# A change to a kernel

A Trainium2 kernel in raw Bass. Each change is traced through the code before it is run; then its result is given, and at the end why.

## The inputs

From the reference program:

~~~python
D_MODEL = 1024
BATCH = 1
SEQ = 256
DEPTH = 2
DEC_BATCH = 1
DEC_SEQ = 32
PAST_LEN = 256
CHUNK = 64
D_RNN = D_MODEL
RNN_BLOCKS = 16
RNN_BW = D_RNN // RNN_BLOCKS
CONV_W = 4
RG_C = 8.0
HEAD_DIM = 64
N_Q_HEADS = D_MODEL // HEAD_DIM
N_KV_HEADS = 2
GQA = N_Q_HEADS // N_KV_HEADS
WINDOW = 128
WIN_CHUNKS = WINDOW // CHUNK
ROPE_THETA = 10000.0
N_EXPERTS = 64
TOP_K = 8
N_GROUPS = 8
TOPK_GROUPS = 4
D_EXPERT = 256
D_SHARED = 256
ROUTED_SCALE = 2.5
MOE_BLOCK = 128
DN_ALPHA = (2 * DEPTH) ** 0.25
DN_BETA = (8 * DEPTH) ** -0.25
LN_EPS = 1e-5
Q_OFF = D_RNN
K_OFF = Q_OFF + N_Q_HEADS * HEAD_DIM
V_OFF = K_OFF + N_KV_HEADS * HEAD_DIM
GR_OFF = V_OFF + N_KV_HEADS * HEAD_DIM
GA_OFF = GR_OFF + D_MODEL
IN_COLS = GA_OFF + D_MODEL
kernel_name = 'hawk_swa_moe_streaming_step'
~~~

The reference program's inputs, by name, type and shape:

~~~text
x_prompt: float32 [1, 256, 1024]
x_sample: float32 [1, 32, 1024]
cache_k: float32 [2, 1, 128, 2, 64]
cache_v: float32 [2, 1, 128, 2, 64]
state_h: float32 [2, 1, 1024]
state_conv: float32 [2, 1, 3, 1024]
w_in: float32 [2, 1024, 4352]
conv_w: float32 [2, 4, 1024]
conv_b: float32 [2, 1024]
w_a: float32 [2, 16, 64, 64]
b_a: float32 [2, 1024]
w_x: float32 [2, 16, 64, 64]
b_x: float32 [2, 1024]
a_param: float32 [2, 1024]
sinks: float32 [2, 16]
w_br_rnn: float32 [2, 1024, 1024]
w_br_attn: float32 [2, 1024, 1024]
w_out: float32 [2, 1024, 1024]
ln1_g: float32 [2, 1024]
ln1_b: float32 [2, 1024]
w_router: float32 [2, 1024, 64]
e_bias: float32 [2, 64]
w1: float32 [2, 64, 1024, 256]
w3: float32 [2, 64, 1024, 256]
w2: float32 [2, 64, 256, 1024]
ws1: float32 [2, 1024, 256]
ws3: float32 [2, 1024, 256]
ws2: float32 [2, 256, 1024]
ln2_g: float32 [2, 1024]
ln2_b: float32 [2, 1024]
~~~

## The kernel

This version passes the check below. Parts that the changes do not touch are left out, as marked.

~~~python
from contextlib import ExitStack
import concourse.bass as bass
from concourse import mybir
F32 = mybir.dt.float32
F32R = mybir.dt.float32r
I32 = mybir.dt.int32
ALU = mybir.AluOpType
ACT = mybir.ActivationFunctionType
AX_X = mybir.AxisListType.X
P = 128
D = 1024
KC = D // P
TP, TS = 256, 32
T = TP + TS
TOK = [(0, 128), (128, 128), (256, 32)]
NT = len(TOK)
# ... lines 17 to 35 left out
CAP = 64
SWAP = (0, 1, 5, 6)
FILL = (0, 1, 4, 5, 6, 7, 2, 3)
QUAD = 4
NQUAD = NE // QUAD
MAX_ROUNDS = -(-T // CAP)
# ... lines 42 to 44 left out
V_CW, V_CB, V_BA, V_BX, V_AP, V_G1, V_B1, V_G2, V_B2, V_H0, V_CS = 0, 4, 5, 6, 7, 8, 9, 10, 11, 12, 13
NV = 16
CONSTS = dict(ident=P, upper=P, ones=P, mask=3 * P, cos=T, sin=T, iota=QUAD * CAP, pads=4, thr=MAX_ROUNDS - 1, valid=NT, blank=NT)
# ... lines 48 to 54 left out
Z_RNN, Z_K, Z_V, Z_QL, Z_GATE, Z_OUT, Z_FILL1, Z_SH2, Z_FILL2, Z_N = 0, 8, 9, 10, 34, 50, 58, 66, 74, 82
Z_DEEP = 6
Z_HALF = Z_N // 2
Z_FIRST = KC // 2
PIECES = ([("in", 256 * j) for j in range(4)] + [("in", K_OFF)] + [("in", Q_OFF + 256 * j) for j in range(4)]
          + [("in", GR_OFF + 256 * j) for j in range(8)]
          + [(n, 256 * j) for j in range(4) for n in ("br_rnn", "br_attn")]
          + [("out", 256 * j) for j in range(4)] + [("router", 0), ("s1", 0), ("s3", 0), ("s2", 0)])
ND = len(PIECES)
D_IN, D_KV, D_Q, D_G, D_BR, D_OUT, D_ROUTER = 0, 4, 5, 9, 17, 25, 29
RING = 3
SPLIT = list(range(D_IN + 1, D_KV)) + list(range(D_Q, D_G)) + list(range(D_G + 4, D_ROUTER))
# ... lines 67 to 85 left out
def z_count(L, i):
    return Z_FIRST + L * Z_HALF + i // 2
def build(nc, inp, out, depth, alpha):
    with ExitStack() as ctx:
        def sb(name, shape, dt=F32, scope=ctx):
            return scope.enter_context(nc.sbuf_tensor(name, shape, dt))
# ... lines 92 to 100 left out
        parts_r = low_place("parts", [P, QUAD * 3 * KC * DE])
        experts = sb("experts", [P, QUAD, 3, KC * DE])
        dense_lo = low_place("dense_lo", [P, RING, KC * 256])
        dense = sb("dense", [P, RING, KC * 256])
        xT = sb("xT", [P, KC, T])
# ... lines 106 to 115 left out
        fold = sb("fold", [P, NE])
        stats_of = sb("stats_of", [P, NT, 2, 6])
        mv = sb("mv", [P, NT, 2])
        gate = sb("gate", [P, NT, NE])
        rank = sb("rank", [P, NT, NE])
        rounds = sb("rounds", [P, 2], I32)
        small = sb("small", [P, 4, depth, KC])
        st_rows = sb("st_rows", [P, P])
        k_rows = sb("k_rows", [P, 2, P])
        s1 = ExitStack()
        B1 = sb("B1", [P, KC, XC], scope=s1)
        B3 = sb("B3", [P, KC, XC], scope=s1)
        o_lo = low_place("o_lo", [P, KC, T])
        qT = sb("qT", [P, KC, T], scope=s1)
        s1a = ExitStack()
        wax = sb("wax", [P, 2, KC, P], scope=s1a)
        s1a.close()
        S = sb("S", [P, 2, 2, 3 * P], scope=s1)
        PTa = sb("PTa", [P, 2, 2, 3 * P], scope=s1)
        kT = sb("kT", [P, T], scope=s1)
        v = sb("v", [P, NT, NKV * HD], scope=s1)
        tmp = sb("tmp", [P, 2, U], scope=s1)
        rot = tmp[:, :, 0:T]
        st = sb("st", [P, 8, KC], scope=s1)
        ats = sb("ats", [P, 2, 5, 4], scope=s1)
        m_lo = low_place("m_lo", [P, KC, T])
        B4 = sb("B4", [P, KC, XC], scope=s1)
        h_lo = low_place("h_lo", [P, KC, T])
        B2 = sb("B2", [P, KC, XC], scope=s1)
        s1.close()
        B1f, B2f, B3f, B4f = (b[:, :, :].rearrange("p c t -> p (c t)") for b in (B1, B2, B3, B4))
        gr_s = B1f[:, 0:KC * T].rearrange("p (c t) -> p c t", c=KC)
        ga_s = B3f[:, 0:KC * T].rearrange("p (c t) -> p c t", c=KC)
        hT = B2f[:, 0:KC * T].rearrange("p (c t) -> p c t", c=KC)
        mT = B4f[:, 0:KC * T].rearrange("p (c t) -> p c t", c=KC)
        yP = hT
        u_, a_, gx_, gl_ = (f[:, 0:KC * U].rearrange("p (c t) -> p c t", c=KC) for f in (B2f, B2f, B3f, B4f))
        uF, aF, gxF, glF = (f[:, 0:KC * U] for f in (B2f, B2f, B3f, B4f))
# ... lines 154 to 164 stand in the diff
        hidT = sb("hidT", [P, ME, 2 * CAP], scope=s2)
        s2b = ExitStack()
        rt = sb("rt", [P, NT, NE], scope=s2b)
        rt2 = sb("rt2", [P, NT, NE], scope=s2b)
        m8 = sb("m8", [P, NT, NG, 8], scope=s2b)
        gsp = sb("gsp", [P, NT, 12], scope=s2b)
        gs2 = sb("gs2", [P, NT, 12], scope=s2b)
        g8 = sb("g8", [P, NT, 8], scope=s2b)
        gm = sb("gm", [P, NT, NG], scope=s2b)
        t8 = sb("t8", [P, NT, 8], scope=s2b)
        sel = sb("sel", [P, NT, NE], scope=s2b)
        score = sb("score", [P, NT, NE], scope=s2b)
        tr = sb("tr", [P, NT, 8], scope=s2b)
        rs = sb("rs", [P, 8], scope=s2b)
        hs = sb("hs", [P, ME, T], scope=s2b)
        s2b.close()
        yh = sb("yh", [P, 2, D], F32R, scope=s2)
        yl = sb("yl", [P, 2, D], F32R, scope=s2)
        gsl = sb("gsl", [P, 2], scope=s2)
        ffT = sb("ffT", [P, KC, T], scope=s2)
        s2.close()
        lgT = ffT[:, 0, :]
        raw = B1f[:, 0:2 * depth * P].rearrange("p (k l c) -> p k l c", k=2, l=depth)
        parts = parts_r[:, 6 * KC * DE:12 * KC * DE]
        _w, _t = KC * 256, KC * T
        whi = parts[:, 0:2 * _w].rearrange("p (b x) -> p b x", b=2)
        o_hi, m_hi, h_hi = (parts[:, 2 * _w + j * _t:2 * _w + (j + 1) * _t].rearrange("p (c t) -> p c t", c=KC) for j in range(3))
        x_hi, x_lo = o_hi, m_hi
        last_g, last_b = dense[:, 0, 0:D], dense[:, 1, 0:D]
        kS = experts[:, QUAD // 2:QUAD, :, :].rearrange("p e j x -> p (e j x)")[:, 2 * _w + 3 * _t:2 * _w + 3 * _t + T]
        as_f = lambda x: x.bitcast(F32)
        ident_in = sem("ident_in")
        consts_in = sem("consts_in")
        vectors_in = sem("vectors_in")
        cached_in = sem("cached_in")
        x_in = sem("x_in")
        rows_ready = sem("rows_ready")
        rows_kept = sem("rows_kept")
# ... lines 203 to 212 left out
        w13_in = [sem(f"w13_in{e}") for e in range(QUAD)]
        w2_in = [sem(f"w2_in{e}") for e in range(QUAD)]
        wax_zero = sem("wax_zero")
        wax_in = sem("wax_in")
        z_ready = [sem(f"z_ready{b}") for b in range(2)]
        z_free = [sem(f"z_free{b}") for b in range(2)]
# ... lines 219 to 260 left out
        tok_act = sem("tok_act")
# ... lines 262 to 266 left out
        xh_ready = sem("xh_ready")
        xl_ready = sem("xl_ready")
# ... lines 269 to 281 left out
        og_ready = sem("og_ready")
# ... lines 283 to 292 left out
        ohT_full = sem("ohT_full")
# ... lines 294 to 299 left out
        def wait_piece_used(eng, L, d):
            kind, at = PIECES[d]
            if d < D_KV:
                i = Z_RNN + 2 * d + 1
# ... lines 304 to 320 left out
            eng.wait_ge(z_ready[i % 2], z_count(L, i) + 1)
# ... lines 322 to 324 left out
        def _(sp):
            sp.dma_start(cst[:, 0:P], inp["consts"][:, 0:P]).then_inc(ident_in, 16)
            xp = inp["x_prompt"].rearrange("b (t p) d -> p (b t) d", p=P)
            sp.dma_start(tok[:, 0:2, :], xp).then_inc(x_in, 16)
            sp.dma_start(tok[0:TS, 2, :], inp["x_sample"].rearrange("b t d -> (b t) d")).then_inc(x_in, 16)
            sp.dma_start(cst[:, P:NCONST], inp["consts"][:, P:NCONST]).then_inc(consts_in, 16)
            def load_piece(L, d):
# ... lines 332 to 338 left out
                elif L > 0:
                    sp.wait_ge(z_ready[1], Z_FIRST + L * Z_HALF - (Z_N - Z_SH2 - KC) // 2)
# ... lines 341 to 343 left out
                elif kind == "s2":
# ... lines 345 to 349 left out
            def load_w13(L, i, es):
                for e in es:
                    at = L * NE + i * QUAD + e
# ... lines 353 to 355 left out
            def load_w2(L, i, u):
                for e in (2 * u, 2 * u + 1):
                    at = L * NE + i * QUAD + e
# ... lines 359 to 386 left out
            for t in range(NT - 1):
                sp.wait_ge(y_rows, t + 1)
                sp.dma_start(yp[t], tok[:, t, :]).then_inc(y_stored, 16)
            sp.wait_ge(y_rows, NT)
            sp.dma_start(out["y_sample"].rearrange("b t d -> (b t) d"), tok[0:TS, 2, :]).then_inc(y_stored, 16)
            sp.wait_ge(y_stored, NT * 16)
        @block.gpsimd
        def _(pool):
# ... lines 395 to 401 left out
            for L in range(depth):
                for b in range(2):
                    pool.wait_ge(z_free[b], Z_FIRST + L * Z_HALF)
# ... lines 405 to 412 left out
                pool.wait_ge(z_free[Z_V % 2], z_count(L, Z_V) + 1)
# ... lines 414 to 431 left out
            for b in range(2):
                pool.wait_ge(z_ready[b], z_count(depth - 1, Z_SH2 + KC))
# ... lines 434 to 437 left out
        def _(pe):
            mm, transpose = nc.tensor.matmul, nc.tensor.transpose
            def bank_of(L, i):
                if Z_DEEP <= i < Z_GATE:
                    pe.wait_ge(z_free[i % 2], z_count(L, i - Z_DEEP) + 1)
                elif i >= Z_GATE:
                    pe.wait_ge(z_free[i % 2], z_count(L, i))
                return ps[:, z_bank(i), :]
            def over_features(bank, d, col, rhs, n):
                w = dense[:, d % RING, :].rearrange("p (k c) -> p k c", k=KC)
                for k in range(KC):
                    last = mm(bank[:, 0:n], w[:, k, col:col + P], rhs(k), start=k == 0, stop=k == KC - 1)
                return last
# ... lines 451 to 465 left out
            def fill_xT(wait):
                wait(0)
                wait(1)
                for c in range(KC):
                    for t, (at, n) in enumerate(TOK[:-1]):
                        transpose(ps[:, FILL[c], at:at + n], tok[0:n, t, c * P:c * P + P], ident[0:n, 0:n])
                at, n = TOK[-1]
                for c in range(KC):
                    transpose(ps[:, FILL[c], at:at + n], tok[0:n, NT - 1, c * P:c * P + P], ident[0:n, 0:n])\
                        .then_inc(z_ready[c % 2], 1)
            def turn_chunk(src, t, c):
                at, n = TOK[t]
                return transpose(ps[0:n, 2 + 2 * t + c // 4, c % 4 * P:c % 4 * P + P], src[:, c, at:at + n], ident)
            def to_tokens(src):
                for t in range(NT):
                    for h in range(2):
                        for c in range(4 * h, 4 * h + 4):
                            last = turn_chunk(src, t, c)
                        last.then_inc(tok_ps, 1)
            def keep_clock(bank, n):
                for _ in range(n):
                    mm(ps[:, bank, :], ident, cst[:, 0:512], start=True, stop=True)
            for s in (w13_done, w2_done, c_full, ohT_full, hid_turned, xg_full):
                pe.sem_inc(s, FREE)
            pe.wait_ge(ident_in, 16)
            pe.wait_ge(x_in, 32)
            fill_xT(lambda c: None)
            pe.wait_ge(vectors_in, VECTOR_DMAS * 16)
            pe.wait_ge(cached_in, CACHED_DMAS * 16)
            for b in range(2):
                pe.wait_ge(z_free[b], Z_FIRST)
            for l in range(depth):
                transpose(ps[:, 6, l * P:l * P + P], raw[:, 0, l, :], ident)
                last = transpose(ps[:, 7, l * P:l * P + P], raw[:, 1, l, :], ident)
            last.then_inc(rows_ready, 1)
            pe.wait_ge(consts_in, 16)
            done = pe.alloc_register("quads_done")
            rounds_reg = pe.alloc_register("rounds")
# ... lines 504 to 516 stand in the diff
                piece(L, D_KV)
                over_features(bank_of(L, Z_K), D_KV, 0, xk, T).then_inc(z_ready[Z_K % 2], 1)
                bank = bank_of(L, Z_V)
                w = dense[:, D_KV % RING, :].rearrange("p (k c) -> p k c", k=KC)
                for t, (at, n) in enumerate(TOK):
                    for k in range(KC):
                        last = mm(bank[0:n, t * P:t * P + P], xT[:, k, at:at + n], w[:, k, P:2 * P], start=k == 0, stop=k == KC - 1)
                last.then_inc(z_ready[Z_V % 2], 1)
                pe.wait_ge(wax_in, (L + 1) * 64)
                for c in range(KC):
                    i = z_q(c)
                    over_parts(L, bank_of(L, i), D_Q + c // 2, c % 2 * P, x_hi, x_lo).then_inc(z_ready[i % 2], 1)
                    pe.wait_ge(u_ready, L * KC + c + 1)
                    for j in range(2):
                        i = z_lru(c, j)
                        mm(bank_of(L, i)[:, 0:U], wax[:, j, c, :], u_[:, c, :], start=True, stop=True).then_inc(z_ready[i % 2], 1)
                for b in range(2):
                    pe.wait_ge(z_free[b], z_count(L, Z_GATE))
                def gate_chunks(ms):
                    for m in ms:
                        if m >= KC:
                            over_parts(L, bank_of(L, Z_GATE + m), D_G + m // 2, m % 2 * P, x_hi, x_lo).then_inc(z_ready[m % 2], 1)
                            continue
                        if m % 2 == 0:
                            piece(L, D_G + m // 2)
                        over_features(bank_of(L, Z_GATE + m), D_G + m // 2, m % 2 * P, xk, T).then_inc(z_ready[m % 2], 1)
                def pair_scores(c):
                    if c == 0:
                        pe.wait_ge(s_exp, L * (KC + 1) + 1)
                    else:
                        pe.wait_ge(s_masked, L * KC + c)
                    for h in range(2):
                        lo, hi = h * HD, h * HD + HD
                        keys = kT if h == c // 4 else kS
                        mm(ps[:, 2 + h, 0:TP], qT[lo:hi, c, P:TP], keys[lo:hi, 0:TP], start=True, stop=True)
                        last = mm(ps[:, 2 + h, TP:TP + P], qT[lo:hi, c, 0:P], keys[lo:hi, 0:P], start=True, stop=True)
                    last.then_inc(s_scores, 1)
                pe.wait_ge(q_ready, L * (KC + 1) + KC + 1)
# ... lines 555 to 577 left out
                pe.wait_ge(z_free[Z_V % 2], z_count(L, Z_V) + 1)
# ... lines 579 to 631 left out
                for m in range(KC):
                    ready = (lambda k: pe.wait_ge(m_lo_ready, L * KC + k + 1)) if m == 0 else None
                    over_parts(L, bank_of(L, Z_OUT + m), D_OUT + m // 2, m % 2 * P, m_hi, m_lo, ready).then_inc(z_ready[m % 2], 1)
# ... lines 635 to 640 left out
                for c in range(4, KC):
                    pe.wait_ge(z_free[c % 2], z_count(L, Z_OUT + c) + 1)
# ... lines 643 to 646 left out
                for b in range(2):
                    pe.wait_ge(z_free[b], z_count(L, Z_OUT + KC))
                keep_clock(0, 5)
                pe.wait_ge(tok_act, (2 * L + 1) * NT)
                pe.wait_ge(tok_dve, 2 * L + 1)
                fill_xT(lambda c: bank_of(L, Z_FILL1 + c))
                piece(L, D_ROUTER)
                w = dense[:, D_ROUTER % RING, 0:KC * NE].rearrange("p (k c) -> p k c", k=KC)
                for k in range(KC):
                    pe.wait_ge(z_free[k % 2], z_count(L, Z_FILL1 + k) + 1)
                    last = mm(ps[k % 2 * NE:(k % 2 + 1) * NE, 0, 0:T], w[:, k, :], xT[:, k, :], start=k < 2, stop=k >= KC - 2)
# ... lines 658 to 662 left out
                def shared_up(j):
                    piece(L, D_ROUTER + 1 + j)
                    for m in range(ME):
                        last = over_features(ps[:, 4 + 2 * j + m, :], D_ROUTER + 1 + j, m * P, xk, T)
# ... lines 667 to 676 left out
                def shared_down():
# ... lines 678 to 681 left out
                    for c in range(KC):
                        bank = bank_of(L, Z_SH2 + c)
                        for m in range(ME):
                            last = mm(bank[:, 0:T], w[:, m, c * P:c * P + P], hs[:, m, :], start=m == 0, stop=m == ME - 1)
                        last.then_inc(z_ready[c % 2], 1)
                    for b in range(2):
                        pe.wait_ge(z_free[b], z_count(L, Z_SH2 + KC))
                def gather(n, added, js=range(4)):
                    pe.wait_ge(oh_ready, n + 1)
                    pe.wait_ge(c_added, FREE + added * KC)
                    for j in js:
                        for k in (2 * j, 2 * j + 1):
                            o = ps[:, SWAP[j], k % 2 * 256:k % 2 * 256 + 256]
                            x = slice(k * P, k * P + P)
                            if k == 0:
                                pe.wait_ge(xh_ready, (L + 1) * NT)
                                pe.wait_ge(xl_ready, (L + 1) * NT)
                            if k == 4:
                                pe.wait_ge(sh_hid, (L + 1) * ME)
                            for t in range(NT - 1):
                                mm(o, xh[:, t, x], oh[:, t, :], start=t == 0, stop=False)
                                mm(o, xl[:, t, x], oh[:, t, :], start=False, stop=False)
                            last = mm(o, xh[:, NT - 1, x], oh[:, NT - 1, :], start=False, stop=True)
                        last.then_inc(xg_full, 1)
                def up(n, u, first=False):
                    if not first:
# ... lines 708 to 711 left out
                    for k in range(KC):
                        if first and k % 2 == 0:
                            pe.wait_ge(xg_kept, n * 4 + (k // 2 + 1))
                        for e in (2 * u, 2 * u + 1):
                            last = mm(ps[e % 2 * CAP:(e % 2 + 1) * CAP, 2, :], xg[:, k, e * CAP:e * CAP + CAP],
# ... lines 717 to 723 left out
                def down(n, u):
# ... lines 725 to 728 left out
                    for b in range(2):
                        for m in range(ME):
                            for e in (2 * u, 2 * u + 1):
                                last = mm(ps[e % 2 * CAP:(e % 2 + 1) * CAP, 3 + b, :], hidT[:, m, e % 2 * CAP:(e % 2 + 1) * CAP],
# ... lines 733 to 751 left out
                def quad(n, first=False, last=False):
                    if not first:
# ... lines 754 to 756 left out
                    if not first:
# ... lines 758 to 768 left out
                def round_of(q, meanwhile=None):
                    gather(q, q)
                    up(q, 0, first=True)
                    if meanwhile:
                        meanwhile()
                    quad(q, first=True)
# ... lines 775 to 790 left out
                if L < depth - 1:
                    pe.wait_ge(tok_act, (2 * L + 2) * NT)
                    pe.wait_ge(tok_dve, 2 * L + 2)
                    fill_xT(lambda c: bank_of(L, Z_FILL2 + c))
        @block.scalar
        def _(act):
# ... lines 797 to 801 left out
            for at, name in ((V_CB, "conv_b"), (V_BA, "b_a"), (V_BX, "b_x"), (V_AP, "a_param"), (V_G1, "ln1_g"),
                             (V_B1, "ln1_b"), (V_G2, "ln2_g"), (V_B2, "ln2_b")):
# ... lines 804 to 806 left out
            def z_item(L, i):
                act.wait_ge(z_ready[i % 2], z_count(L, i) + 1)
                if Z_K <= i < Z_GATE:
                    act.wait_ge(z_free[i % 2], z_count(L, i))
                return ps[:, z_bank(i), :]
            for c in range(0, KC, 2):
                act.wait_ge(z_ready[0], c // 2 + 1)
                activation(xT[:, c, :], ps[:, FILL[c], 0:T], ACT.Copy).then_inc(z_free[0], 1)
# ... lines 815 to 822 left out
            def norm_rows(L, k):
# ... lines 824 to 828 left out
                for t, (at, n) in enumerate(TOK):
# ... lines 830 to 832 left out
                    for h in range(2) if t < NT - 1 else (1,):
                        last = activation(tok[0:n, t, 512 * h:512 * h + 512], ps[0:n, 2 + 2 * t + h, :], ACT.Identity,
                                          bias=mv[0:n, t, 0:1], scale=mv[0:n, t, 1:2])
                    last.then_inc(tok_act, 1)
            def norm_back(L, g, b, first):
                for c in range(0, KC, 2):
                    act.wait_ge(z_ready[0], z_count(L, first + c) + 1)
                    bank = ps[:, FILL[c], :]
                    activation(xT[:, c, :], bank[:, 0:T], ACT.Identity, bias=prm_all[:, L, b * KC + c:b * KC + c + 1],
                               scale=prm_all[:, L, g * KC + c:g * KC + c + 1]).then_inc(z_free[0], 1)
# ... lines 843 to 848 left out
            for L in range(depth):
                for h in range(2):
                    c = slice(h * 4, h * 4 + 4)
                    for b in range(2):
                        act.wait_ge(z_free[b], Z_FIRST - KC // 2 + L * Z_HALF + 2 * h + 2)
                    activation(x_hi[:, c, :], xT[:, c, :], ACT.Copy).then_inc(x_hi_ready, 1)
# ... lines 855 to 857 left out
                for m in range(KC):
                    bank = z_item(L, Z_RNN + m)
                    activation(B1[:, m, CONV_W - 1:CONV_W - 1 + TP], bank[:, 0:TP], ACT.Copy)
                    activation(B1[:, m, XC - TS:XC], bank[:, TP:T], ACT.Copy).then_inc(z_free[m % 2], 1)
                    act.wait_ge(z_free[m % 2], z_count(L, Z_RNN + m) + 1)
# ... lines 863 to 867 left out
                def turn_halves(i, c):
                    n = L * (KC + 1) + c + 1
                    act.wait_ge(z_ready[i % 2], z_count(L, i) + 1)
# ... lines 871 to 879 left out
                activation(v[0:TS, 2, :], bank[0:TS, 2 * P:3 * P], ACT.Copy).then_inc(z_free[Z_V % 2], 1)
# ... lines 881 to 883 left out
                for c in range(KC):
                    turn_halves(z_q(c), c)
                    for j, (dst, b) in enumerate(((gx_, V_BX), (gl_, V_BA))):
                        i = z_lru(c, j)
                        bank = z_item(L, i)
                        activation(dst[:, c, :], bank[:, 0:U], ACT.Sigmoid, bias=prm_all[:, L, b * KC + c:b * KC + c + 1])\
                            .then_inc(z_free[i % 2], 1)
                    if c in (1, 3):
                        high_parts(L, 5 + c // 2)
                def keep_gates(ms):
                    for m in ms:
                        bank = z_item(L, Z_GATE + m)
                        dst = gr_s[:, m, :] if m < KC else ga_s[:, m - KC, :]
                        activation(dst, bank[:, 0:T], ACT.Tanh, scale=0.5).then_inc(z_free[m % 2], 1)
# ... lines 898 to 905 left out
                for b in range(2):
                    act.wait_ge(z_free[b], z_count(L, Z_GATE))
# ... lines 908 to 932 left out
                            activation(S[:, w, h, lo:hi], S[:, w, h, lo:hi], ACT.Exp, bias=ats[:, w, 1, x:x + 1],
                                       scale=SCALE, accum_out=ats[:, w, 2, x:x + 1])
                    activation(ats[:, w, 4, :], ats[:, w, 3, :], ACT.Exp).then_inc(s_exp, 1)
                exponentials(0)
                for c in range(KC):
                    n = L * (KC + 1) + c + 1
                    w = c % 2
                    if c == H_WITH:
                        act.wait_ge(h_scan, L + 1)
                        activation(h_hi[:, :, 0:TP], gl_[:, :, 0:TP], ACT.Copy)
                        activation(h_hi[:, :, TP:T], gl_[:, :, US:U], ACT.Copy).then_inc(h_hi_ready, 1)
                    if c == 0:
                        keep_gates(GATES_WITH[c])
                    if c < KC - 1:
                        exponentials(c + 1)
                    if c > 0:
                        keep_gates(GATES_WITH[c])
                    act.wait_ge(s_pT, n + 1)
                    act.wait_ge(s_o, L * (KC + 1) + max(c, 1))
                    activation(PTa[:, w, 0, :], ps[:, 4, 0:3 * P], ACT.Copy)
                    activation(PTa[:, w, 1, :], ps[:, 5, 0:3 * P], ACT.Copy).then_inc(s_pT_kept, 1)
                    if c in HIGH_WITH:
                        high_parts(L, F_G + HIGH_WITH.index(c))
                act.wait_ge(o_ready, (L + 1) * (KC + 1))
                activation(o_hi[:, :, :], qT[:, :, :], ACT.Copy).then_inc(o_hi_ready, 1)
                for j in range(KC // 2):
                    high_parts(L, F_BR + 2 * j + 2)
                    for m in (2 * j, 2 * j + 1):
                        act.wait_ge(br_used, L * KC + m + 1)
                        activation(m_hi[:, m, :], mT[:, m, :], ACT.Copy).then_inc(m_hi_ready, 1)
                    high_parts(L, F_BR + 2 * j + 3)
                high_parts(L, F_BR + 10)
                high_parts(L, F_BR + 11)
                norm_rows(L, 0)
                norm_back(L, V_G1, V_B1, Z_FILL1)
                def keep_high(t):
                    n = TOK[t][1]
                    activation(xh[0:n, t, :].rearrange("p (k f) -> p f k", k=KC),
# ... lines 971 to 977 stand in the diff
                activation(score[:, 0:2, :], ps[:, 2, 0:2 * NE].rearrange("p (t e) -> p t e", t=2), ACT.Sigmoid)
                activation(score[0:TS, 2, :], ps[0:TS, 2, 2 * NE:3 * NE], ACT.Sigmoid).then_inc(score_ready, 1)
                keep_high(2)
                act.wait_ge(kv_stored, (L + 1) * 64)
                act.wait_ge(sh_ready, L * 2 + 1)
                for m in range(ME):
                    activation(hs[:, m, :], ps[:, 4 + m, 0:T], ACT.Silu).then_inc(sh_silu, 1)
                def keep_gathered(n, js=range(4)):
                    act.wait_ge(w13_done, FREE + n * 2)
                    for j in js:
                        act.wait_ge(xg_full, FREE + n * 4 + (j + 1))
                        for k in (2 * j, 2 * j + 1):
                            last = activation(xg[:, k, :], ps[:, SWAP[j], k % 2 * 256:k % 2 * 256 + 256], ACT.Identity,
                                              bias=gperm_all[:, L, 1, k:k + 1], scale=gperm_all[:, L, 0, k:k + 1])
                        last.then_inc(xg_kept, 1)
                def silu(n, u):
                    p = n * 2 + u
                    act.wait_ge(w13_done, FREE + p + 1)
                    act.wait_ge(hid_turned, FREE + p)
                    activation(hid[:, :], ps[:, 2, 0:DE], ACT.Silu).then_inc(silu_done, 1)
                def keep_hidden(n, u):
                    p = n * 2 + u
                    act.wait_ge(w2_done, FREE + p * 2)
                    act.wait_ge(hid_turned, FREE + p + 1)
                    activation(hidT[:, :, :].rearrange("p m s -> p (m s)"), ps[:, 2, 0:ME * P], ACT.Copy).then_inc(hidT_ready, 1)
                def high_part(n, u):
                    p = n * 2 + u
                    act.wait_ge(ohT_ready, FREE + p + 1)
                    act.wait_ge(c_full, FREE + n * KC)
                    for b in range(2):
                        act.wait_ge(w2_done, FREE + p * 2 + (b + 1))
                        activation(yh[:, u, 512 * b:512 * b + 512], ps[:, 3 + b, :], ACT.Identity, scale=gsl[:, u:u + 1])\
                            .then_inc(yh_ready, 1)
                def quad(n, last=False):
                    silu(n, 0)
                    keep_hidden(n, 0)
                    high_part(n, 0)
# ... lines 1015 to 1038 left out
                if L < depth - 1:
                    norm_back(L, V_G2, V_B2, Z_FILL2)
        @block.vector
        def _(dve):
# ... lines 1043 to 1050 left out
            def z_item(L, i):
                dve.wait_ge(z_ready[i % 2], z_count(L, i) + 1)
                if Z_K <= i < Z_GATE:
                    dve.wait_ge(z_free[i % 2], z_count(L, i))
# ... lines 1055 to 1057 left out
            for c in range(1, KC, 2):
                dve.wait_ge(z_ready[1], c // 2 + 1)
                V.tensor_copy(xT[:, c, :], ps[:, FILL[c], 0:T]).then_inc(z_free[1], 1)
# ... lines 1061 to 1112 left out
            def stats(L, k, eps, second_halves=False):
# ... lines 1114 to 1139 left out
                V.tensor_scalar(tok[0:n, t, 0:512], ps[0:n, 2 + 2 * t, :], mv[0:n, t, 1:2], mv[0:n, t, 0:1],
                                ALU.mult, ALU.add).then_inc(tok_dve, 1)
            def norm_back(L, g, b, first):
                for c in range(1, KC, 2):
                    dve.wait_ge(z_ready[1], z_count(L, first + c) + 1)
                    bank = ps[:, FILL[c], :]
                    V.tensor_scalar(xT[:, c, :], bank[:, 0:T], prm_all[:, L, g * KC + c:g * KC + c + 1],
                                    prm_all[:, L, b * KC + c:b * KC + c + 1], ALU.mult, ALU.add).then_inc(z_free[1], 1)
# ... lines 1148 to 1150 left out
            for L in range(depth):
                for b in range(2):
                    dve.wait_ge(z_free[b], Z_FIRST + L * Z_HALF)
                prm = prm_all[:, L, :]
                for h in range(2):
                    c = slice(h * 4, h * 4 + 4)
                    dve.wait_ge(x_hi_ready, 2 * L + h + 1)
                    V.tensor_tensor(x_lo[:, c, :], xT[:, c, :], as_f(x_hi[:, c, :]), ALU.subtract).then_inc(x_lo_ready, 1)
# ... lines 1159 to 1175 left out
                for c in range(-1, KC):
# ... lines 1177 to 1181 left out
                    V.tensor_tensor(dst, bank[:, 0:T], C["cos"], ALU.mult).then_inc(z_free[i % 2], 1)
                    link(V.tensor_tensor(rot[:, c % 2, :], rot[:, c % 2, :], C["sin"], ALU.mult))
                    dve.wait_ge(z_free[i % 2], z_count(L, i) + 1)
# ... lines 1185 to 1214 left out
                for b in range(2):
                    dve.wait_ge(z_free[b], z_count(L, Z_GATE))
# ... lines 1217 to 1264 left out
                    if c > 0:
                        keep_output(c - 1)
                    if c in LOW_WITH:
                        low_parts(L, F_G + LOW_WITH.index(c))
                keep_output(KC - 1)
                low_parts(L, F_BR + 1)
                dve.wait_ge(o_hi_ready, L + 1)
                V.tensor_tensor(o_lo[:, :, :], qT[:, :, :], as_f(o_hi[:, :, :]), ALU.subtract).then_inc(o_lo_ready, 1)
                dve.wait_ge(out_rows, 2 * L + 2)
                V.tensor_copy(st_rows[0:8 * KC, :], ps[0:8 * KC, 7, 0:P]).then_inc(out_kept, 1)
                dve.wait_ge(z_free[0], z_count(L, Z_OUT))
                dve.wait_ge(z_free[1], z_count(L, Z_OUT))
                def low_merged(m):
                    dve.wait_ge(m_hi_ready, L * KC + m + 1)
                    V.tensor_tensor(m_lo[:, m, :], mT[:, m, :], as_f(m_hi[:, m, :]), ALU.subtract).then_inc(m_lo_ready, 1)
                for j in range(KC // 2):
                    for m in (2 * j, 2 * j + 1):
                        dve.wait_ge(br_rnn_ready, L * KC + m + 1)
                        V.scalar_tensor_tensor(gr_s[:, m, :], gr_s[:, m, :], 1.0, ps[:, 2 + m % 2, 0:T], ALU.add, ALU.mult)
                    low_parts(L, F_BR + 2 * j + 2)
                    for m in (2 * j, 2 * j + 1):
                        dve.wait_ge(br_ready, L * KC + m + 1)
                        link(V.scalar_tensor_tensor(ga_s[:, m, :], ga_s[:, m, :], 1.0, ps[:, 4 + m % 2, 0:T], ALU.add, ALU.mult))
                        V.tensor_tensor(mT[:, m, :], gr_s[:, m, :], ga_s[:, m, :], ALU.add).then_inc(br_used, 1)
                        if m > 2 * j:
                            low_merged(m - 1)
                    low_merged(2 * j + 1)
                    low_parts(L, F_BR + 2 * j + 3)
                for m in range(KC):
                    bank = z_item(L, Z_OUT + m)
                    V.scalar_tensor_tensor(yP[:, m, :], xT[:, m, :], 2.0 * alpha, bank[:, 0:T], ALU.mult, ALU.add)\
                        .then_inc(z_free[m % 2], 1)
                    if m == 1 or m == 3:
                        low_parts(L, F_BR + 10 + m // 2)
                    if m == 5:
                        for t in range(NT):
                            half_moments(L, 0, t, 0, t + 1)
                stats(L, 0, 4.0 * LN_EPS, second_halves=True)
# ... lines 1303 to 1309 stand in the diff
                    low = xl[:, t, :] if t < NT - 1 else xh[TS:2 * TS, t, :]
                    V.tensor_tensor(low.rearrange("p (k f) -> p f k", k=KC),
# ... lines 1312 to 1321 stand in the diff
                dve.wait_ge(score_ready, L + 1)
                link(V.tensor_tensor(rt[:, :, :], score[:, :, :], b3(ebias_all[:, L, :], NE), ALU.add), plain=True)
                for t in range(NT):
                    for g in range(NG):
                        last = V.max(m8[:, t, g, :], rt[:, t, g * EPG:(g + 1) * EPG])
                link(last)
                link(V.tensor_tensor(gsp[:, :, 0:NG], m8[:, :, :, 0], m8[:, :, :, 1], ALU.add), plain=True)
                for t in range(NT):
                    last = V.max(g8[:, t, :], gsp[:, t, 0:NG])
                link(last)
                link(V.tensor_copy(tr[:, :, 0:TOPG], g8[:, :, 0:TOPG]), plain=True)
                for t in range(NT):
                    last = V.match_replace(gs2[:, t, :], tr[:, t, :], gsp[:, t, :], MARK)
                link(last)
                link(V.tensor_scalar(gm[:, :, :], gs2[:, :, 0:NG], MARK, None, ALU.is_equal))
                r4 = lambda x: x.rearrange("p t (g e) -> p t g e", g=NG)
                gb = gm[:, :, :].rearrange("p t (g o) -> p t g o", o=1).to_broadcast((P, NT, NG, EPG))
                link(V.tensor_tensor(r4(rt[:, :, :]), r4(rt[:, :, :]), gb, ALU.mult))
                link(V.tensor_scalar(gm[:, :, :], gm[:, :, :], BIG, -BIG, ALU.mult, ALU.add))
                link(V.tensor_tensor(r4(rt[:, :, :]), r4(rt[:, :, :]), gb, ALU.add), plain=True)
                for t in range(NT):
                    last = V.max(t8[:, t, :], rt[:, t, :])
                link(last, plain=True)
                for t in range(NT):
                    last = V.match_replace(rt2[:, t, :], t8[:, t, :], rt[:, t, :], MARK)
                link(last)
                link(V.tensor_scalar(rt2[:, :, :], rt2[:, :, :], MARK, None, ALU.is_equal))
                valid = C["valid"].rearrange("p (t o) -> p t o", o=1)
                V.tensor_tensor(sel[:, :, :], rt2[:, :, :], valid.to_broadcast((P, NT, NE)), ALU.mult).then_inc(sel_ready, 1)
                dve.wait_ge(sel_ready, L + 1)
                link(V.tensor_tensor(gate[:, :, :], score[:, :, :], sel[:, :, :], ALU.mult))
                link(V.tensor_reduce(rs[:, 0:NT], gate[:, :, :], AX_X, ALU.add))
                link(V.tensor_tensor(rs[:, 0:NT], rs[:, 0:NT], C["blank"], ALU.add))
# ... lines 1355 to 1361 stand in the diff
                link(V.tensor_scalar(rank[:, :, :], rank[:, :, :], -1.0, None, ALU.add))
                link(V.tensor_copy(rank[TS:2 * TS, NT - 1, :], rank[0:TS, NT - 1, :]))
                def one_hot(n, i):
                    dve.wait_ge(xg_full, FREE + n * 4)
                    shape = (P, NT, QUAD, CAP)
                    a = C["iota"].rearrange("p (o e s) -> p o e s", o=1, e=QUAD).to_broadcast(shape)
                    b = rank[:, :, bass.ds(i * QUAD, QUAD)].rearrange("p t (e o) -> p t e o", o=1).to_broadcast(shape)
                    V.tensor_tensor(oh[:, :, :].rearrange("p t (e s) -> p t e s", e=QUAD), a, b, ALU.is_equal)\
                        .then_inc(oh_ready, 1)
                def gated(n, i):
                    dve.wait_ge(oh_ready, n + 1)
                    dve.wait_ge(ohT_full, FREE + n * 2)
                    shape = (P, NT, QUAD, CAP)
                    a = oh[:, :, :].bitcast(F32).rearrange("p t (e s) -> p t e s", e=QUAD)
                    b = gate[:, :, bass.ds(i * QUAD, QUAD)].rearrange("p t (e o) -> p t e o", o=1).to_broadcast(shape)
                    V.tensor_tensor(og[:, :, :].rearrange("p t (e s) -> p t e s", e=QUAD), a, b, ALU.mult).then_inc(og_ready, 1)
                def hidden(n, u):
                    p = n * 2 + u
                    dve.wait_ge(silu_done, p + 1)
                    V.tensor_tensor(hid[:, :], ps[:, 2, DE:2 * DE], hid[:, :], ALU.mult).then_inc(hid_ready, 1)
                def keep_turned(n, u):
                    dve.wait_ge(ohT_full, FREE + n * 2 + (u + 1))
                    V.tensor_reduce(gsl[:, u:u + 1], ps[:, 7, 0:T], AX_X, ALU.add)
                    V.tensor_scalar(ohT[:, u, :], ps[:, 7, 0:T], 0.0, None, ALU.is_gt).then_inc(ohT_ready, 1)
                def low_part(n, u):
                    p = n * 2 + u
                    for b in range(2):
                        dve.wait_ge(yh_ready, p * 2 + (b + 1))
                        x = slice(512 * b, 512 * b + 512)
                        V.scalar_tensor_tensor(yl[:, u, x], ps[:, 3 + b, :], gsl[:, u:u + 1], yh[:, u, x].bitcast(F32),
                                               ALU.mult, ALU.subtract).then_inc(yl_ready, 1)
                def add_output(n):
                    dve.wait_ge(c_added, FREE + n * KC)
                    for c in range(KC):
                        dve.wait_ge(c_full, FREE + n * KC + (c + 1))
                        V.tensor_tensor(ffT[:, c, :], ps[:, SWAP[c % len(SWAP)], 0:T], ffT[:, c, :], ALU.add).then_inc(c_added, 1)
                def quad(n, i, first=False, last=False, hidden0=True):
                    if hidden0:
                        hidden(n, 0)
                    if not first:
                        add_output(n - 1)
                    keep_turned(n, 0)
                    if not last:
                        one_hot(n + 1, i + 1)
                    low_part(n, 0)
                    hidden(n, 1)
                    keep_turned(n, 1)
                    if not last:
                        gated(n + 1, i + 1)
                    low_part(n, 1)
                def meanwhile():
                    link(V.tensor_reduce(rs[:, 4:5], ps[:, 3, NT * NE:(NT + 1) * NE], AX_X, ALU.max))
                    link(V.tensor_scalar(rt[:, 0, 0:MAX_ROUNDS - 1], C["thr"], rs[:, 4:5], None, ALU.is_lt))
                    link(V.tensor_reduce(rs[:, 5:6], rt[:, 0, 0:MAX_ROUNDS - 1], AX_X, ALU.add))
                    V.tensor_scalar(rounds[:, 0:1], rs[:, 5:6], 1.0, None, ALU.add).then_inc(rounds_set, 1)
                    dve.wait_ge(rounds_set, L + 1)
                    dve.wait_ge(sh_ready, L * 2 + 2)
                    for m in range(ME):
                        dve.wait_ge(sh_silu, L * ME + m + 1)
                        V.tensor_tensor(hs[:, m, :], ps[:, 6 + m, 0:T], hs[:, m, :], ALU.mult).then_inc(sh_hid, 1)
                    hidden(q, 0)
                    for c in range(KC):
                        bank = z_item(L, Z_SH2 + c)
                        V.scalar_tensor_tensor(ffT[:, c, :], xT[:, c, :], alpha, bank[:, 0:T], ALU.mult, ALU.add)\
                            .then_inc(z_free[c % 2], 1)
                    for b in range(2):
# ... lines 1428 to 1433 stand in the diff
                    quad(q, 0, first=True, hidden0=not first)
                    with dve.Fori(1, NQUAD - 1) as i:
                        quad(q + i, i)
                    quad(q + (NQUAD - 1), NQUAD - 1, last=True)
                    add_output(q + (NQUAD - 1))
                    V.tensor_scalar(rank[:, :, :], rank[:, :, :], -float(CAP), None, ALU.add).then_inc(next_round, NQUAD)
                    dve.wait_ge(next_round, q + NQUAD)
                    dve.reg_add(done, done, NQUAD)
                q = dve.snap(done)
                round_of(q, first=True)
                dve.wait_ge(rounds_set, L + 1)
                carry_wait(dve)
                nr = dve.value_load(rounds[0:1, 0:1], min_val=1, max_val=MAX_ROUNDS)
                dve.reg_mov(rounds_reg, nr)
                with dve.If_ne(rounds_reg, 1), dve.Fori(1, nr):
                    round_of(dve.snap(done))
                stats(L, 1, LN_EPS)
                if L < depth - 1:
                    low_parts(L + 1, 0)
                if L < depth - 1:
                    norm_back(L, V_G2, V_B2, Z_FILL2)
            dve.wait_ge(affine_in, 32)
            for t, (at, n) in enumerate(TOK):
                dve.wait_ge(tok_act, (2 * depth - 1) * NT + (t + 1))
                if t == NT - 1:
                    dve.wait_ge(tok_dve, 2 * depth)
                link(V.tensor_tensor(tok[0:n, t, :], tok[0:n, t, :], last_g[0:n, :], ALU.mult))
                V.tensor_tensor(tok[0:n, t, :], tok[0:n, t, :], last_b[0:n, :], ALU.add).then_inc(y_rows, 1)
def _constants():
    import numpy as np
    f = np.float32
    c = np.zeros((P, NCONST), f)
    put = lambda k, x: c.__setitem__((slice(None), slice(C_AT[k], C_AT[k] + CONSTS[k])), x)
    row, col = np.arange(P)[:, None], np.arange(P)[None, :]
    put("ident", row == col)
    put("upper", row < col)
    put("ones", 1.0)
    q, kw = row // CHUNK, np.arange(TP)[None, :] // CHUNK
# ... lines 1472 to 1480 left out
    put("iota", np.arange(QUAD * CAP)[None, :] % CAP)
    put("pads", np.array([[4e30, 3e30, 2e30, 1e30]]))
    put("thr", CAP * np.arange(1, MAX_ROUNDS)[None, :])
# ... lines 1484 to 1504 left out
~~~

## The check

Each version is built for the chip and then run in the instruction-level simulator with its race detector on. The run must end, and the outputs must be finite and agree with the reference within bounds. A version can fail by a data race, a semaphore race, a deadlock, NaN or inf, wrong values, a read of memory that it has not written, or a refusal by the build. The simulator fills memory that was never written with NaN and refuses most reads of bytes that still belong to an earlier tile.

## Change 1, to the kernel above

~~~diff
--- before.py
+++ after.py
@@ -154,11 +154,11 @@
         s2 = ExitStack()
         xh = sb("xh", [P, NT, D], F32R, scope=s2)
         xl = sb("xl", [P, NT - 1, D], F32R, scope=s2)
+        oh = sb("oh", [P, NT, QUAD * CAP], F32R, scope=s2)
         s2a = ExitStack()
         tok = sb("tok", [P, NT, D], scope=s2a)
         s2a.close()
         xg = sb("xg", [P, KC, QUAD * CAP], scope=s2)
-        oh = sb("oh", [P, NT, QUAD * CAP], F32R, scope=s2)
         ohT = sb("ohT", [P, 2, T], F32R, scope=s2)
         og = sb("og", [P, NT, QUAD * CAP], scope=s2)
         hid = sb("hid", [P, DE], scope=s2)
@@ -504,13 +504,14 @@
             pe.reg_mov(done, 0)
             for L in range(depth):
                 xk = lambda k: xT[:, k, :]
-                for b in range(2):
-                    pe.wait_ge(z_free[b], Z_FIRST + L * Z_HALF)
+                def xk_filled(k):
+                    pe.wait_ge(z_free[k % 2], Z_FIRST + L * Z_HALF - KC // 2 + k // 2 + 1)
+                    return xT[:, k, :]
                 for m in range(KC):
                     if m == 0:
                         piece(L, D_IN)
                     if m < 2:
-                        over_features(bank_of(L, Z_RNN + m), D_IN, m % 2 * P, xk, T).then_inc(z_ready[m % 2], 1)
+                        over_features(bank_of(L, Z_RNN + m), D_IN, m % 2 * P, xk if m else xk_filled, T).then_inc(z_ready[m % 2], 1)
                         continue
                     ready = (lambda k: pe.wait_ge(x_lo_ready, 2 * L + k // 4 + 1)) if m == 2 else None
                     over_parts(L, bank_of(L, Z_RNN + m), D_IN + m // 2, m % 2 * P, x_hi, x_lo, ready).then_inc(z_ready[m % 2], 1)
@@ -971,7 +972,7 @@
                                tok[0:n, t, :].rearrange("p (f k) -> p f k", k=KC), ACT.Copy).then_inc(xh_ready, 1)
                 act.wait_ge(tok_act, (2 * L + 1) * NT)
                 act.wait_ge(tok_dve, 2 * L + 1)
-                keep_high(0)
+                act.wait_ge(xh_ready, L * NT + 1)
                 keep_high(1)
                 act.wait_ge(logits, L + 1)
                 act.wait_ge(score_clear, L + 1)
@@ -1303,7 +1304,6 @@
                 dve.wait_ge(kv_stored, (L + 1) * 64)
                 V.memset(score[:, 2, :], 0.0).then_inc(score_clear, 1)
                 V.memset(xh[2 * TS:P, NT - 1, :].bitcast(F32), 0.0)
-                norm_back(L, V_G1, V_B1, Z_FILL1)
                 def keep_low(t):
                     n = TOK[t][1]
                     dve.wait_ge(xh_ready, L * NT + t + 1)
@@ -1312,10 +1312,13 @@
                                     tok[0:n, t, :].rearrange("p (f k) -> p f k", k=KC),
                                     xh[0:n, t, :].bitcast(F32).rearrange("p (k f) -> p f k", k=KC), ALU.subtract)\
                         .then_inc(xl_ready, 1)
+                dve.wait_ge(tok_act, 2 * L * NT + 1)
+                V.tensor_copy(xh[:, 0, :].rearrange("p (k f) -> p f k", k=KC),
+                              tok[:, 0, :].rearrange("p (f k) -> p f k", k=KC)).then_inc(xh_ready, 1)
                 keep_low(0)
+                norm_back(L, V_G1, V_B1, Z_FILL1)
                 dve.wait_ge(logits_T, L + 1)
                 V.tensor_copy(lgT, ps[:, 0, 0:T]).then_inc(logits_kept, 1)
-                keep_low(1)
                 b3 = lambda x, k: x.rearrange("p (o k) -> p o k", o=1).to_broadcast((P, NT, k))
                 V.tensor_copy(gsp[:, :, 8:12], b3(C["pads"], 4))
                 V.tensor_copy(tr[:, :, 4:8], b3(C["pads"], 4))
@@ -1355,7 +1358,7 @@
                 link(V.reciprocal(rs[:, 0:NT], rs[:, 0:NT]))
                 rb = rs[:, 0:NT].rearrange("p (t o) -> p t o", o=1).to_broadcast((P, NT, NE))
                 V.scalar_tensor_tensor(gate[:, :, :], gate[:, :, :], ROUTED_SCALE, rb, ALU.mult, ALU.mult).then_inc(gate_ready, 1)
-                keep_low(2)
+                keep_low(1)
                 dve.wait_ge(ranks, L + 1)
                 link(V.scalar_tensor_tensor(rank[:, :, :], ps[:, 3, 0:NT * NE].rearrange("p (t e) -> p t e", t=NT), 1.0,
                                             sel[:, :, :], ALU.add, ALU.mult))
@@ -1428,6 +1431,8 @@
                         dve.wait_ge(z_free[b], z_count(L, Z_SH2 + KC))
                 def round_of(q, first=False):
                     one_hot(q, 0)
+                    if first:
+                        keep_low(2)
                     gated(q, 0)
                     if first:
                         meanwhile()
~~~

### Trace

1. The diff, hunk by hunk.
- Hunk 1: `oh` moves ahead of `tok` in scope `s2`; the SBUF addresses of `oh`, `tok`, `xg` change.
- Hunk 2: PE drops the two layer-top `z_free` waits; `xk_filled` waits per chunk for `m == 0`. Touches `xT`, `z_free[0..1]`, the banks of `Z_RNN + m`.
- Hunk 3: ACT drops `keep_high(0)` and waits on `xh_ready >= L*NT+1`.
- Hunks 4, 5: DVE writes `xh[:, 0, :]` itself and increments `xh_ready`; `norm_back` moves behind `keep_low(0)`; `keep_low(1)` leaves this place.
- Hunk 6: `keep_low(2)` becomes `keep_low(1)`.
- Hunk 7: `keep_low(2)` goes behind `one_hot(q, 0)` of the first round.

2. Layout, bytes per partition from the base of `s2`. `xh` 12288, `xl` 8192, so the next tensor starts at 20480. `tok` is 12288, `xg` 8*256*4 = 8192, `oh` 3*256*4 = 3072, `ohT` 2*288*4 = 2304, `og` 3072.
Before: `tok` 20480 to 32768, overlaid after `s2a.close()` by `xg` (to 28672), `oh` (to 31744), part of `ohT`.
After: `oh` 20480 to 23552; `tok` 23552 to 35840, overlaid by `xg` (to 31744), `ohT` (to 34048), `og` (34048 to 37120). The addresses from `ohT` on are unchanged and the peak does not grow. Tile t of `tok` starts at 23552 + 4096t: tiles 0 and 1 lie under `xg`, tile 2 (31744 to 35840) under `ohT` and the first 1792 bytes of `og`.

3. Does `one_hot(q, 0)` destroy `tok[:, 2]` before the moved `keep_low(2)`? `oh` ends at 23552, where `tok` begins. It does not; that is the purpose of hunk 1.

4. Does `gated(q, 0)` write `og` over tile 2 while `keep_low(2)` reads it? Both are DVE instructions, the read first, in a strict FIFO queue per the Trainium skill's "PSUM — Partial Sum Buffer". The waits in `gated` are `oh_ready` and `ohT_full`, neither of which follows `keep_low(2)`. This write-after-read on one engine rests on queue order alone; it is a possible report, not a certain one. ACT's read of tile 2 is covered: `keep_low(2)` waits `xh_ready >= L*NT+3`. `xg` is written by `keep_gathered` after `xg_full`, which follows `pe.wait_ge(xl_ready, (L + 1) * NT)` in `gather`, so all three `keep_low` reads are finished. PE's reads of `tok` in `fill_xT` precede `norm_back`'s `z_ready` waits on DVE.

5. `oh` now overlays other stage-1 bytes. `one_hot` comes after `ranks`, long after the Z_OUT items and the DVE wait `kv_stored`. The former tenant of those addresses in the same window was `tok`, written even earlier. Closed by the Z_OUT items.

6. Hunk 2, counts. Z_FIRST = 4, Z_HALF = 41, KC//2 = 4. L=0: k=0,1 wait for 1; k=6,7 wait for 4. The first fill increments each `z_free[b]` four times, one per chunk: match. L=1: k=0 waits for 4+41-4+1 = 42; `z_count(0, Z_FILL2) + 1` = 4+37+1 = 42, the increment of `norm_back` for chunk 0. k=7 waits for 45 = Z_FIRST + Z_HALF. At the end of `m == 0`, both semaphores have reached the removed values (k=6, k=7), so `m >= 1` is as before.

7. The removed waits also guarded the output bank: `bank_of` has no wait for i < Z_DEEP. The matmul k=0 of `m == 0` writes `z_bank(0)` after chunk 0 alone is evacuated. `z_bank` is left out. FILL = (0, 1, 4, 5, 6, 7, 2, 3) starts at bank 0; if `z_bank(0)` is 0, the k=0 wait is exactly the evacuation of that bank. At L=0 the prologue waits `z_free[b] >= Z_FIRST` anyway. The deciding line is not printed, so this stays open for L=1 only.

8. `xh_ready` counts, L=0: DVE's copy gives 1; ACT waits for 1, `keep_high(1)` gives 2, `keep_high(2)` gives 3. L=1: 4, 5, 6. ACT's wait fixes the order of increments, so `keep_low(0)`'s wait for `L*NT+1` is met only by DVE's copy, which also orders the same-engine read of `xh[:, 0]`.

9. The new copy reads `tok[:, 0, :]`, 128 partitions. Writer: ACT `norm_rows`, both halves for t < 2, then `tok_act` +1. Per layer there are two `norm_rows`, three increments each. First norm of L=0 gives 1, 2, 3; the wait `2*L*NT+1` = 1 is tile 0. L=1: 7, after 6. Correct. The output `xh` is F32R in SBUF from an F32 source; DVE already writes F32R `xl` with `tensor_tensor`, which shows the engine and memory accept such an output. Whether a copy rounds as ACT's does, the Trainium skill does not say; `xl = tok - xh` is formed from the stored bytes. The write to `xh` over stage-1 bytes follows `dve.wait_ge(kv_stored, ...)`, and DVE passes the Z_OUT items in `z_item`, so PE has finished with `m_hi`, `m_lo`. ACT's earlier writes there feed those matmuls.

10. Deadlock test around the moved `norm_back`. ACT order: `norm_rows`, ACT `norm_back` (waits `z_ready[0]`), then `xh_ready`. DVE: copy needs only `tok_act`, given before. PE `fill_xT` needs `tok_act`, `tok_dve` (from `stats`, earlier). DVE `norm_back` then feeds the router's `z_free[1]` waits. No cycle here.

11. Deadlock test around `keep_low(1)` and `keep_low(2)`. `keep_low(1)` needs `xh_ready` 2, given before `score_ready`. `keep_low(2)` needs 3: `keep_high(2)` directly follows `score_ready`. PE `gather` waits `oh_ready` (given by `one_hot`), then `xl_ready >= (L+1)*3`, given by the next DVE instruction, which waits on nothing from `gather`. `xl_ready` reaches 3 per layer: `first=True` is called once per layer, outside the dynamic loop. `one_hot` waits `xg_full >= FREE + n*4`, unchanged. Is `og` needed by PE before `gather`? `gated` follows `keep_low(2)` without a new wait, so either order resolves.

12. `keep_low(1)` was the neighbour between the `lgT` copy and the `pads` copies; it carried only an `xh_ready` wait, unrelated to `gsp`, `tr`. `keep_low(2)` stood before the `ranks` wait; the rank line reads `sel`, ordered by `sel_ready`. The memset of `xh[2*TS:P, 2]` is read by PE only after `xl_ready`, whose increments follow it in DVE's queue.

13. Later use of `tok`: the second norm rewrites it while it overlays `xg`, `ohT`, `og`; all three are last read ahead of `stats(L, 1)`, through `c_full`. The new overlap with `og` (read for `ohT_full`) precedes that chain.

14. Weighing. No printed line gives a fault certain on every schedule; counts agree in steps 6, 8, 9, 11. Possible ones: the bank of `Z_RNN` at L=1 (unprinted `z_bank`) and the same-engine overwrite of tile 2 by `og`. The riskiest new access is DVE's read of `tok[:, 0, :]`, closed by `dve.wait_ge(tok_act, 2 * L * NT + 1)`. The forecast is a pass, with a data race as the likeliest alternative.

Verdict before the run: it passes the check (chance of passing: 66 in 100).

### Result

The version failed with a data race.

~~~text
RaceCondition: Single-core race (core 0)
WRITE(og) without proper synchronization with prior op READ(tok) which is DVE instruction #423, but this WRITE is only synchronized with DVE instructions through #422.
Prior Instruction I-9361 : DVE TensorTensor wait:S[xh_ready]>=3 out=[dt.float32r@xh_set+100352:[[3072, 32], [1, 128], [128, 8]]] in=[dt.float32@tok_set+2048:[[3072, 32], [1, 1024]], dt.float32@xh_set+2048:[[3072, 32], [1, 128], [128, 8]]] op=AluOpType.subtract  update:S[xl_ready]++1
Current Instruction I-9370 : DVE TensorTensor wait:S[ohT_full]>=R[DVE_tmp_9367] out=[dt.float32@og_set:[[768, 128], [1, 768]]] in=[dt.float32@oh_set:[[768, 128], [1, 768]], dt.float32@gate_set:[[192, 128], [64, 3], [1, 4], [0, 64]]] op=AluOpType.mult  update:S[og_ready]++1
~~~

## Trying a fix

Step 4 names it. I-9361, DVE #423, is `keep_low(2)` reading `tok` at 2048, tile 2; I-9370 is `gated(q, 0)` writing `og` over its last 1792 bytes, ordered only through #422. The repair must order that write after the read's `xl_ready` increment, without losing the new placement.

~~~diff
--- before.py
+++ after.py
@@ -1434,4 +1434,5 @@
                     if first:
                         keep_low(2)
+                        dve.wait_ge(xl_ready, (L + 1) * NT)
                     gated(q, 0)
                     if first:
~~~

`xl_ready` rises three times per layer, all on DVE, so the wait for 3, then 6, covers `keep_low(2)` before `og` and later `ohT` are written. No deadlock arises: the counted instruction is already issued and needs only `xh_ready`, which ACT gives without `gather`. `xg` is already covered by `gather`'s wait. The remaining risk is a fault hidden in layer 1, chiefly the bank of `Z_RNN` under `xk_filled`, whose `z_bank` is not printed. Chance of passing: 86 in 100.

The patched version passed the check.

The run confirms that the added wait orders `keep_low(2)` before `gated(q, 0)`; the patched version was not run on a chip. The patch cures the fault: it adds a real order, and each hunk of the change stays. It gives up only that DVE could start `gated` before the read has completed. The layer 1 start under `xk_filled` also passed, though no run tested that hunk alone.

## Why change 1 failed

The rule comes from the message: a compute write over bytes that an earlier compute instruction of the same engine reads needs a wait or an explicit drain covering that read, and queue order does not count. Before the change `tok` ended below `og`, and its tile 2 lay under `oh` and the start of `ohT`. `keep_low(2)` then stood ahead of the `link` calls on `rank`, which likely supplied the wait before `one_hot`; the body of `link` is left out, so this is inferred.

Harm on a chip is not settled. What the Trainium skill's "VectorE: DVE Perf Modes" measures as stale is a same-engine read after a write, the other order of the two.

The trace in hindsight. Step 4 found the exact pair and recorded that neither wait in `gated` follows `keep_low(2)`. It then called it "a possible report, not a certain one". It allowed that a strict FIFO queue might satisfy the check, but the check does not take queue order for completion. The printed code waits on same-engine semaphores, as in `dve.wait_ge(sel_ready, L + 1)`, `dve.wait_ge(oh_ready, n + 1)` and `dve.wait_ge(next_round, q + NQUAD)`. Each of these three orders a read after a write, so they showed that queue order is not relied on for that case; the message shows that the check asks the same of a write after a read. The missing edge is missing on every schedule.

Step 14 is therefore false in "No printed line gives a fault certain on every schedule", and it named the wrong riskiest access. The byte counts of step 2 and the semaphore counts of steps 6, 8, 9 and 11 hold. The other suspicion, the PE bank in step 7, concerns lines that the patched version keeps, and the check did not object to them.

To carry over. When a change reorders scoped SBUF allocations, or moves the last read of an overlaid tensor or the first write of its new tenant, recompute the byte overlaps. For each overlap, require that semaphore waits or explicit drains, directly or through other engines, order the first write of the new tenant after the completion of that last read, even when both run on the same engine.
